# A change to a kernel

A Trainium2 kernel in Tile for eight cores. Each change is traced through the code before it is run; then its result is given, and at the end why.

## The inputs

From the reference program:

~~~python
D_MODEL = 1024
BATCH = 1
SEQ = 1024
DEPTH = 1
N_MIXERS = 2
EXPAND = 2
BRANCH = EXPAND * D_MODEL
EPS = 1e-6
DA_HEAD = 64
DA_HEADS = BRANCH // (2 * DA_HEAD)
DA_VDIM = 2 * DA_HEAD
Q_BLOCK = 128
S5_GROUP = 16
S5_GROUPS = BRANCH // S5_GROUP
S5_STATE = 64
S5_CHUNK = 128
DT_MIN = 1e-3
DT_MAX = 1e-1
kernel_name = "hybrid_diffattn_s5_gated"
_drawn_inputs = setup_float32
def setup_float32(seed: int = 0) -> dict:
    key = jax.random.key(0)
    ks = jax.random.split(key, 32)
    nrm = jax.random.normal
    f32 = jnp.float32
    D, E, G, P, C = D_MODEL, BRANCH, S5_GROUPS, S5_STATE, S5_GROUP
    inp = {}
    inp['x'] = nrm(ks[0], (BATCH, SEQ, D), f32)
    inp['l0_norm_g'] = 1.0 + 0.02 * nrm(ks[1], (D,), f32)
    inp['l0_w_in'] = nrm(ks[2], (D, 4 * E), f32) * D ** -0.5
    inp['l0_q_norm_g'] = 1.0 + 0.02 * nrm(ks[3], (DA_HEAD,), f32)
    inp['l0_k_norm_g'] = 1.0 + 0.02 * nrm(ks[4], (DA_HEAD,), f32)
    inp['l0_lam_q1'] = 0.1 * nrm(ks[5], (DA_HEAD,), f32)
    inp['l0_lam_k1'] = 0.1 * nrm(ks[6], (DA_HEAD,), f32)
    inp['l0_lam_q2'] = 0.1 * nrm(ks[7], (DA_HEAD,), f32)
    inp['l0_lam_k2'] = 0.1 * nrm(ks[8], (DA_HEAD,), f32)
    inp['l0_head_norm_g'] = 1.0 + 0.02 * nrm(ks[9], (DA_VDIM,), f32)
    inp['l0_w_out'] = nrm(ks[10], (E, D), f32) * E ** -0.5
    inp['l1_norm_g'] = 1.0 + 0.02 * nrm(ks[11], (D,), f32)
    inp['l1_w_in'] = nrm(ks[12], (D, 2 * E), f32) * D ** -0.5
    n = jnp.arange(P, dtype=f32)
    inp['l1_lam_re'] = -0.5 + 0.01 * nrm(ks[13], (G, P), f32)
    inp['l1_lam_im'] = jnp.pi * n[None, :] + 0.01 * nrm(ks[14], (G, P), f32)
    inp['l1_log_dt'] = jax.random.uniform(ks[15], (G,), f32, math.log(DT_MIN), math.log(DT_MAX))
    inp['l1_b_re'] = nrm(ks[16], (G, P, C), f32) * (2.0 * C) ** -0.5
    inp['l1_b_im'] = nrm(ks[17], (G, P, C), f32) * (2.0 * C) ** -0.5
    inp['l1_c_re'] = nrm(ks[18], (G, C, P), f32) * (2.0 * P) ** -0.5
    inp['l1_c_im'] = nrm(ks[19], (G, C, P), f32) * (2.0 * P) ** -0.5
    inp['l1_d'] = 1.0 + 0.1 * nrm(ks[20], (E,), f32)
    inp['l1_w_glu'] = nrm(ks[21], (E, E), f32) * E ** -0.5
    inp['l1_b_glu'] = 0.01 * nrm(ks[22], (E,), f32)
    inp['l1_w_out'] = nrm(ks[23], (E, D), f32) * E ** -0.5
    return inp
def setup_float32(seed=0):
    import zlib
    import numpy as np
    out = dict(_drawn_inputs(seed))
    spreads = {}
    factors = {'l0_norm_g': 3.065,
     'l0_q_norm_g': 5.629,
     'l0_k_norm_g': 7.119,
     'l0_lam_q1': 8.0,
     'l0_lam_k2': 3.383,
     'l0_head_norm_g': 5.855}
    for name, (base, spread) in spreads.items():
        noise = np.random.default_rng([zlib.crc32(name.encode()), seed]).standard_normal(out[name].shape)
        drawn = base * np.exp(spread * noise) if base else spread * noise
        out[name] = __import__('jax').numpy.asarray(drawn.astype(out[name].dtype))
    for name, factor in factors.items():
        out[name] = (out[name] * factor).astype(out[name].dtype)
    return out
def setup_inputs():
    return {k: jnp.asarray(v).astype(jnp.bfloat16) for k, v in setup_float32(0).items()}
~~~

## The kernel

This version passes the check below.

~~~python
import numpy as np
from concourse import mybir
import concourse.bass as bass
F32 = mybir.dt.float32
BF16 = mybir.dt.bfloat16
F16 = mybir.dt.float16
ALU = mybir.AluOpType
AF = mybir.ActivationFunctionType
AX = mybir.AxisListType
S = 1024
D = 1024
NT = 8
NEG = -1.0e30
EPS = 1e-6
PHASES = [[4, 5, 6, 7], [2, 3], [0, 1]]
def input_shard_spec():
    return {}
def kernel(tc, ins, outs):
    nc = tc.nc
    out = outs[0]
    x = ins["x"][0]
    w_in, w_out = ins["l0_w_in"], ins["l0_w_out"]
    slopes = (2.0 ** (-8.0 * np.arange(1, 17) / 16)).astype(np.float32).reshape(8, 2)
    slopes_t = nc.inline_tensor(slopes, name="slopes_tab")
    ident_t = nc.inline_tensor(np.eye(128, dtype=np.float16), name="ident_tab")
    from contextlib import ExitStack
    with ExitStack() as st:
        cst = st.enter_context(tc.sbuf_pool(name="cst", bufs=1))
        big = st.enter_context(tc.sbuf_pool(name="big", bufs=1))
        wk = st.enter_context(tc.sbuf_pool(name="wk", bufs=2))
        sm = st.enter_context(tc.sbuf_pool(name="sm", bufs=4))
        ps_proj = st.enter_context(tc.psum_pool(name="ps_proj", bufs=2))
        ps_s = st.enter_context(tc.psum_pool(name="ps_s", bufs=2))
        ps_t = st.enter_context(tc.psum_pool(name="ps_t", bufs=1))
        ps_o = st.enter_context(tc.psum_pool(name="ps_o", bufs=1))
        nc.scalar.preload_act_table_set("natural_log_exp_and_others")
        pid = nc.sync.partition_id()
        pid_a = nc.scalar.partition_id()
        pid_g = nc.gpsimd.partition_id()
        xT = big.tile([128, 8, S], BF16, name="xT")
        xt = []
        wq = [big.tile([128, 4, 512], BF16, name="wq%d" % i) for i in range(2)]
        wv = big.tile([128, 8, 512], BF16, name="wv")
        w_v = w_in[:, :].rearrange("(kt p) c -> p kt c", p=128)
        for hf in range(2):
            for j in range(2):
                nc.scalar.dma_start(out=wq[hf][:, :, j * 256:(j + 1) * 256],
                                    in_=w_v[:, hf * 4:(hf + 1) * 4, bass.ds(pid_a * 256 + 2048 * j, 256)])
        for t in range(NT):
            nc.sync.dma_start_transpose(out=xT[:, :, t * 128:(t + 1) * 128], in_=x[t * 128:(t + 1) * 128, :])
            xt.append(wk.tile([128, D], BF16, name="xt", bufs=3))
            nc.sync.dma_start(out=xt[t][:], in_=x[t * 128:(t + 1) * 128, :])
            if t == 3:
                for j in range(2):
                    nc.sync.dma_start(out=wv[:, :, j * 256:(j + 1) * 256],
                                      in_=w_v[:, :, bass.ds(pid * 256 + 2048 * (j + 2), 256)])
        g_sb = cst.tile([128, 8], BF16, name="g_sb")
        qg = cst.tile([128, 1], BF16, name="qg")
        kg = cst.tile([128, 1], BF16, name="kg")
        hg = cst.tile([128, 1], BF16, name="hg")
        lamv = cst.tile([128, 4, 64], BF16, name="lamv")
        slp = cst.tile([128, 2], F32, name="slp")
        ident = cst.tile([128, 128], F16, name="ident")
        nc.gpsimd.dma_start(out=g_sb[:], in_=ins["l0_norm_g"][:].rearrange("(kt p) -> p kt", p=128))
        nc.gpsimd.dma_start(out=ident[:], in_=ident_t[:, :])
        for m in range(2):
            nc.gpsimd.dma_start(out=qg[m * 64:(m + 1) * 64, :], in_=ins["l0_q_norm_g"][:].unsqueeze(1))
            nc.gpsimd.dma_start(out=kg[m * 64:(m + 1) * 64, :], in_=ins["l0_k_norm_g"][:].unsqueeze(1))
        nc.gpsimd.dma_start(out=slp[:], in_=slopes_t[bass.ds(pid_g, 1), :].to_broadcast([128, 2]))
        for n, nm in enumerate(("l0_lam_q1", "l0_lam_k1", "l0_lam_q2", "l0_lam_k2")):
            nc.gpsimd.dma_start(out=lamv[:, n, :], in_=ins[nm][:].unsqueeze(0).to_broadcast([128, 64]))
        nc.gpsimd.dma_start(out=hg[:], in_=ins["l0_head_norm_g"][:].unsqueeze(1))
        wo = big.tile([128, 16, D], BF16, name="wo")
        for q in range(4):
            nc.sync.dma_start(out=wo[:, q * 4:(q + 1) * 4, :],
                              in_=w_out[q * 512:(q + 1) * 512, :].rearrange("(kt p) c -> p kt c", p=128))
        xo = []
        for n, tl in enumerate(PHASES):
            nT = len(tl)
            M = 16 * nT
            ng, N = 128 // M, 8 * M
            xp = big.tile([128, N], BF16, name="xo%d" % n)
            for g in range(ng):
                for j, t in enumerate(tl):
                    nc.sync.dma_start(out=xp[g * M + j * 16:g * M + (j + 1) * 16, :],
                                      in_=x[bass.ds(pid * 16 + t * 128, 16), g * N:(g + 1) * N])
            xo.append(xp)
        ramp = wk.tile([128, 1024], F32, name="sb", bufs=4)
        nc.gpsimd.iota(ramp[:], pattern=[[1, S]], base=-896, channel_multiplier=0, allow_small_or_imprecise_dtypes=True)
        bias = cst.tile([128, 2, S], F32, name="bias")
        gk = cst.tile([128, 1], F32, name="gk")
        hg8 = cst.tile([128, 1], F32, name="hg8")
        ld = cst.tile([128, 2], F32, name="ld")
        lj = cst.tile([128, 64], F32, name="lj")
        le = cst.tile([128, 2], F32, name="le")
        nlam = cst.tile([128, 1], F32, name="nlam")
        wf = big.tile([128, 8, 512], F16, name="wf")
        wg = big.tile([128, 8, 512], F16, name="wg")
        g32 = cst.tile([128, 8], F32, name="g32")
        nc.vector.tensor_copy(out=g32[:], in_=g_sb[:])
        for kt in range(8):
            src = wq[kt // 4][:, kt % 4, :]
            if kt % 4 == 3:
                nc.scalar.mul(out=wf[:, kt, :], in_=src, mul=g32[:, kt:kt + 1])
            else:
                nc.vector.tensor_scalar_mul(out=wf[:, kt, :], in0=src, scalar1=g32[:, kt:kt + 1])
        nc.vector.tensor_mul(out=gk[:], in0=qg[:], in1=kg[:])
        nc.vector.tensor_scalar_mul(out=gk[:], in0=gk[:], scalar1=0.125)
        for h in range(2):
            nc.gpsimd.tensor_scalar(out=bias[:, h, :], in0=ramp[:], scalar1=slp[:, h:h + 1], scalar2=0.0,
                                    op0=ALU.mult, op1=ALU.add)
            nc.gpsimd.affine_select(out=bias[:, h, 896:], in_=bias[:, h, 896:], pattern=[[-1, 128]],
                                    compare_op=ALU.is_ge, fill=NEG, base=0, channel_multiplier=1)
        for kt in range(8):
            nc.gpsimd.tensor_scalar(out=wg[:, kt, :], in0=wv[:, kt, :], scalar1=g32[:, kt:kt + 1], scalar2=0.0,
                                    op0=ALU.mult, op1=ALU.add)
        QT = big.tile([128, 2, S], F16, name="QT")
        KT = big.tile([128, 2, S], F16, name="KT")
        V = big.tile([128, NT, 256], F16, name="V")
        ZR = [big.tile([128, 4, 256], F32, name="ZR%d" % i) for i in range(2)]
        rall = big.tile([128, NT], F32, name="rall")
        def project_qk(t):
            ts = slice(t * 128, (t + 1) * 128)
            qk = ps_proj.tile([128, 512], F32, name="pj")
            for kt in range(8):
                nc.tensor.matmul(qk[:], lhsT=xT[:, kt, ts], rhs=wf[:, kt, :], start=kt == 0, stop=kt == 7)
            sq = wk.tile([128, 512], F32, name="sq")
            nc.scalar.activation(sq[:], qk[:], AF.Square)
            junk = wk.tile([128, D], BF16, name="xsq", bufs=1)
            ssx = sm.tile([128, 1], F32, name="ssx")
            nc.scalar.activation(junk[:], xt[t][:], AF.Square, accum_out=ssx[:])
            cat = sm.tile([128, 9], F32, name="cat")
            em = sm.tile([128, 1], F32, name="em")
            ss8 = sm.tile([128, 8], F32, name="ss8")
            nc.vector.tensor_scalar(out=cat[:, 8:9], in0=ssx[:], scalar1=1.0 / D, scalar2=EPS, op0=ALU.mult, op1=ALU.add)
            nc.vector.tensor_scalar_mul(out=em[:], in0=cat[:, 8:9], scalar1=EPS)
            nc.vector.tensor_reduce(out=ss8[:], in_=sq[:].rearrange("p (g d) -> p g d", g=8), axis=AX.X, op=ALU.add)
            nc.vector.tensor_scalar(out=cat[:, 0:8], in0=ss8[:], scalar1=1.0 / 64, scalar2=em[:], op0=ALU.mult, op1=ALU.add)
            lnc = sm.tile([128, 9], F32, name="lnc")
            rst = sm.tile([128, 9], F32, name="rst")
            nc.scalar.activation(lnc[:], cat[:], AF.Ln)
            nc.scalar.activation(rst[:], lnc[:], AF.Exp, scale=-0.5)
            nc.gpsimd.tensor_copy(out=rall[:, t:t + 1], in_=rst[:, 8:9])
            qkn = wk.tile([128, 512], F16, name="qkn", bufs=1)
            nc.vector.tensor_tensor(out=qkn[:].rearrange("p (g d) -> p g d", g=8), in0=qk[:].rearrange("p (g d) -> p g d", g=8),
                                    in1=rst[:, 0:8].unsqueeze(2).to_broadcast([128, 8, 64]), op=ALU.mult)
            tp = ps_t.tile([128, 1024], F16, name="tp")
            for u in range(4):
                nc.tensor.transpose(tp[:, u * 128:(u + 1) * 128], qkn[:, u * 128:(u + 1) * 128], ident[:])
            nc.scalar.copy(out=QT[:, :, ts], in_=tp[:, 0:256].rearrange("p (h q) -> p h q", h=2))
            nc.vector.tensor_scalar_mul(out=KT[:, :, ts], in0=tp[:, 256:512].rearrange("p (h q) -> p h q", h=2), scalar1=gk[:])
        def project_vz(t):
            ts = slice(t * 128, (t + 1) * 128)
            vz = ps_proj.tile([128, 512], F32, name="pj")
            for kt in range(8):
                nc.tensor.matmul(vz[:], lhsT=xT[:, kt, ts], rhs=wg[:, kt, :], start=kt == 0, stop=kt == 7)
            nc.scalar.mul(out=V[:, t, :], in_=vz[:, 0:256], mul=rall[:, t:t + 1])
            nc.vector.tensor_scalar(out=ZR[t // 4][:, t % 4, :], in0=vz[:, 256:512], scalar1=rall[:, t:t + 1], scalar2=-40.0,
                                    op0=ALU.mult, op1=ALU.max)
        def gates(b):
            e1 = wk.tile([128, 4, 256], F32, name="e1", bufs=1)
            nc.scalar.activation(e1[:], ZR[b][:], AF.Exp, scale=-1.0)
            nc.scalar.activation(e1[:], e1[:], AF.Ln, bias=1.0)
            nc.scalar.activation(e1[:], e1[:], AF.Exp, scale=-1.0)
            nc.gpsimd.tensor_tensor(out=ZR[b][:], in0=ZR[b][:], in1=e1[:], op=ALU.mult)
        state = {}
        def front(i):
            kl = 128 * (i + 1)
            qs = slice(i * 128, (i + 1) * 128)
            ls = sm.tile([128, 2, 2], F32, name="ls")
            Ws = []
            for h in range(2):
                P = []
                sp = [ps_s.tile([128, 1024], F32, name="sp") for m in range(2)]
                for c0 in range(0, kl, 512):
                    c1 = min(kl, c0 + 512)
                    for m in range(2):
                        ms = slice(m * 64, (m + 1) * 64)
                        nc.tensor.matmul(sp[m][:, c0:c1], lhsT=QT[ms, h, qs], rhs=KT[ms, h, c0:c1], start=True, stop=True)
                for m in range(2):
                    sb = wk.tile([128, 1024], F32, name="sb", bufs=4)
                    nm = sm.tile([128, 1], F32, name="nm")
                    nc.vector.tensor_tensor_reduce(out=sb[:, :kl], in0=sp[m][:, :kl], in1=bias[:, h, S - kl:], scale=-1.0,
                                                   scalar=3.0e38, op0=ALU.add, op1=ALU.min, accum_out=nm[:])
                    p = wk.tile([128, 1024], F16, name="p%d" % m, bufs=3)
                    nc.scalar.activation(p[:, :kl], sb[:, :kl], AF.Exp, scale=-1.0, bias=nm[:], accum_out=ls[:, h, m:m + 1])
                    P.append(p)
                cf = sm.tile([128, 1], F32, name="cf")
                nc.vector.reciprocal(out=cf[:], in_=ls[:, h, 1:2])
                nc.vector.scalar_tensor_tensor(out=cf[:], in0=ls[:, h, 0:1], scalar=nlam[:], in1=cf[:], op0=ALU.mult, op1=ALU.mult)
                W = wk.tile([128, 1024], F16, name="W", bufs=3)
                if i <= 1:
                    nc.vector.scalar_tensor_tensor(out=W[:, :kl], in0=P[1][:, :kl], scalar=cf[:], in1=P[0][:, :kl],
                                                   op0=ALU.mult, op1=ALU.add)
                else:
                    nc.gpsimd.tensor_scalar(out=P[1][:, :kl], in0=P[1][:, :kl], scalar1=cf[:], scalar2=0.0, op0=ALU.mult, op1=ALU.add)
                    nc.gpsimd.tensor_tensor(out=W[:, :kl], in0=P[1][:, :kl], in1=P[0][:, :kl], op=ALU.add)
                Ws.append(W)
            state[i] = (ls, Ws)
        def back(i, dst):
            kl = 128 * (i + 1)
            ls, Ws = state.pop(i)
            po = ps_o.tile([128, 256], F32, name="po")
            for h in range(2):
                W = Ws[h]
                tp = ps_t.tile([128, 1024], F16, name="tp")
                for kb in range(i + 1):
                    nc.tensor.transpose(tp[:, kb * 128:(kb + 1) * 128], W[:, kb * 128:(kb + 1) * 128], ident[:])
                WT = wk.tile([128, 1024], F16, name="WT")
                if h == 0 and i % 2 == 0:
                    nc.scalar.copy(out=WT[:, :kl], in_=tp[:, :kl])
                else:
                    nc.vector.tensor_copy(out=WT[:, :kl], in_=tp[:, :kl])
                for kb in range(i + 1):
                    nc.tensor.matmul(po[:, h * 128:(h + 1) * 128], lhsT=WT[:, kb * 128:(kb + 1) * 128],
                                     rhs=V[:, kb, h * 128:(h + 1) * 128], start=kb == 0, stop=kb == i)
            so = sm.tile([128, 2], F32, name="so")
            jo = wk.tile([128, 128], F32, name="jo", bufs=1)
            for h in range(2):
                nc.scalar.activation(jo[:], po[:, h * 128:(h + 1) * 128], AF.Square, accum_out=so[:, h:h + 1])
            e2 = sm.tile([128, 2], F32, name="e2")
            nc.vector.scalar_tensor_tensor(out=e2[:], in0=ls[:, :, 0], scalar=EPS, in1=ls[:, :, 0], op0=ALU.mult, op1=ALU.mult)
            nc.vector.scalar_tensor_tensor(out=e2[:], in0=so[:], scalar=1.0 / 128, in1=e2[:], op0=ALU.mult, op1=ALU.add)
            nc.scalar.activation(e2[:], e2[:], AF.Ln)
            nc.scalar.activation(e2[:], e2[:], AF.Exp, scale=-0.5)
            for h in range(2):
                nc.vector.scalar_tensor_tensor(out=dst[:, h * 128:(h + 1) * 128], in0=po[:, h * 128:(h + 1) * 128],
                                               scalar=e2[:, h:h + 1], in1=ZR[i // 4][:, i % 4, h * 128:(h + 1) * 128],
                                               op0=ALU.mult, op1=ALU.mult)
        groups = [list(range(8))]
        ov = out[0] if len(out.shape) == 3 else out[:, :]
        def finish_phase(n, o_p):
            tl = PHASES[n]
            nT = len(tl)
            M = 16 * nT
            ng, N = 128 // M, 8 * M
            og = big.tile([M, 8, 256], F16, name="og%d" % n)
            with tc.collective(replica_groups=groups, shared_outs=[og[:]], sems=1) as cc:
                (recv,) = cc.sems
                inc = cc.remote_dma_broadcast_einops(og[:], o_p[:], remote_sem=recv, rearrange="R (S a) t c -> S (t a) R c")
                cc.wait_inc(recv, inc, acquire=[og[:]])
            oT = big.tile([128, 16, M], F16, name="oT%d" % n)
            per = min(16, 1024 // M)
            for b in range(16 // per):
                tp = ps_t.tile([128, 1024], F16, name="tp")
                for u in range(per):
                    kt = b * per + u
                    nc.tensor.transpose(tp[:, u * M:(u + 1) * M], og[:, kt // 2, (kt % 2) * 128:(kt % 2 + 1) * 128], ident[:M, :M])
                nc.vector.tensor_scalar_mul(out=oT[:, b * per:(b + 1) * per, :],
                                            in0=tp[:, :per * M].rearrange("p (u q) -> p u q", u=per), scalar1=hg8[:])
            pr = ps_proj.tile([128, 512], F32, name="pj")
            for kt in range(16):
                for g in range(ng):
                    nc.tensor.matmul(pr[g * M:(g + 1) * M, :N], lhsT=oT[:, kt, :], rhs=wo[:, kt, g * N:(g + 1) * N],
                                     start=kt == 0, stop=kt == 15)
            mine = big.tile([128, N], BF16, name="mine%d" % n)
            nc.vector.tensor_tensor(out=mine[:], in0=pr[:, :N], in1=xo[n][:], op=ALU.add)
            every = big.tile([128, ng * nT, N], BF16, name="every%d" % n)
            with tc.collective(replica_groups=groups, shared_outs=[every[:]], sems=1) as cc:
                (recv,) = cc.sems
                inc = cc.remote_dma_broadcast_einops(every[:], mine[:], remote_sem=recv, repeat="R (g a) f -> S (R a) g f",
                                                     sizes={"a": 16})
                cc.wait_inc(recv, inc, acquire=[every[:]])
            for g in range(ng):
                nc.sync.dma_start(out=ov[tl[0] * 128:(tl[0] + nT) * 128, g * N:(g + 1) * N].rearrange("(t p) f -> p t f", p=128),
                                  in_=every[:, g * nT:(g + 1) * nT, :])
        for t in range(NT):
            project_qk(t)
        nc.vector.tensor_scalar_mul(out=hg8[:], in0=hg[:], scalar1=0.8)
        for n in range(2):
            nc.vector.tensor_tensor_reduce(out=lj[:], in0=lamv[:, 2 * n, :], in1=lamv[:, 2 * n + 1, :], scale=1.0,
                                           scalar=0.0, op0=ALU.mult, op1=ALU.add, accum_out=ld[:, n:n + 1])
        nc.scalar.activation(le[:], ld[:], AF.Exp)
        nc.vector.scalar_tensor_tensor(out=nlam[:], in0=le[:, 1:2], scalar=-0.2, in1=le[:, 0:1],
                                       op0=ALU.add, op1=ALU.subtract)
        order = [t for tl in PHASES for t in reversed(tl)]
        front(order[0])
        for t in range(0, 4):
            project_vz(t)
        gates(0)
        for t in range(4, 8):
            project_vz(t)
        gates(1)
        k = 0
        for n, tl in enumerate(PHASES):
            o_p = big.tile([128, len(tl), 256], F16, name="o_p%d" % n)
            for t in reversed(tl):
                k += 1
                if k < NT:
                    front(order[k])
                back(t, o_p[:, t - tl[0], :])
            finish_phase(n, o_p)
~~~

## The check

Each version is built for the chip and then run in the instruction-level simulator with its race detector on. The run must end, and the outputs must be finite and agree with the reference within bounds. A version can fail by a data race, a semaphore race, a deadlock, NaN or inf, wrong values, a read of memory that it has not written, or a refusal by the build. The simulator fills memory that was never written with NaN and refuses most reads of bytes that still belong to an earlier tile. Tile gives a tile its slot at its first write; tiles of one tag take their slots in the order in which the code first writes them, while other ready work may be reordered; a deadlock over slots is found when the kernel is built.

## Change 1, to the kernel above

~~~diff
--- before.py
+++ after.py
@@ -33,7 +33,6 @@
         ps_s = st.enter_context(tc.psum_pool(name="ps_s", bufs=2))
         ps_t = st.enter_context(tc.psum_pool(name="ps_t", bufs=1))
         ps_o = st.enter_context(tc.psum_pool(name="ps_o", bufs=1))
-        nc.scalar.preload_act_table_set("natural_log_exp_and_others")
         pid = nc.sync.partition_id()
         pid_a = nc.scalar.partition_id()
         pid_g = nc.gpsimd.partition_id()
@@ -46,14 +45,22 @@
             for j in range(2):
                 nc.scalar.dma_start(out=wq[hf][:, :, j * 256:(j + 1) * 256],
                                     in_=w_v[:, hf * 4:(hf + 1) * 4, bass.ds(pid_a * 256 + 2048 * j, 256)])
-        for t in range(NT):
-            nc.sync.dma_start_transpose(out=xT[:, :, t * 128:(t + 1) * 128], in_=x[t * 128:(t + 1) * 128, :])
+        nc.scalar.preload_act_table_set("natural_log_exp_and_others")
+        def load_x(t):
             xt.append(wk.tile([128, D], BF16, name="xt", bufs=3))
             nc.sync.dma_start(out=xt[t][:], in_=x[t * 128:(t + 1) * 128, :])
-            if t == 3:
-                for j in range(2):
-                    nc.sync.dma_start(out=wv[:, :, j * 256:(j + 1) * 256],
-                                      in_=w_v[:, :, bass.ds(pid * 256 + 2048 * (j + 2), 256)])
+        def load_xT(t):
+            nc.sync.dma_start_transpose(out=xT[:, :, t * 128:(t + 1) * 128], in_=x[t * 128:(t + 1) * 128, :])
+        load_xT(0)
+        load_xT(1)
+        load_x(0)
+        load_x(1)
+        for t in range(2, NT):
+            load_xT(t)
+            load_x(t)
+        for j in range(2):
+            nc.sync.dma_start(out=wv[:, :, j * 256:(j + 1) * 256],
+                              in_=w_v[:, :, bass.ds(pid * 256 + 2048 * (j + 2), 256)])
         g_sb = cst.tile([128, 8], BF16, name="g_sb")
         qg = cst.tile([128, 1], BF16, name="qg")
         kg = cst.tile([128, 1], BF16, name="kg")
@@ -117,7 +124,7 @@
         QT = big.tile([128, 2, S], F16, name="QT")
         KT = big.tile([128, 2, S], F16, name="KT")
         V = big.tile([128, NT, 256], F16, name="V")
-        ZR = [big.tile([128, 4, 256], F32, name="ZR%d" % i) for i in range(2)]
+        ZR = [big.tile([128, 4, 256], F16, name="ZR%d" % i) for i in range(2)]
         rall = big.tile([128, NT], F32, name="rall")
         def project_qk(t):
             ts = slice(t * 128, (t + 1) * 128)
@@ -167,8 +174,8 @@
         def front(i):
             kl = 128 * (i + 1)
             qs = slice(i * 128, (i + 1) * 128)
-            ls = sm.tile([128, 2, 2], F32, name="ls")
-            Ws = []
+            ls = sm.tile([128, 2, 2], F32, name="ls", bufs=8)
+            Ws, Ps = [], []
             for h in range(2):
                 P = []
                 sp = [ps_s.tile([128, 1024], F32, name="sp") for m in range(2)]
@@ -185,15 +192,18 @@
                     p = wk.tile([128, 1024], F16, name="p%d" % m, bufs=3)
                     nc.scalar.activation(p[:, :kl], sb[:, :kl], AF.Exp, scale=-1.0, bias=nm[:], accum_out=ls[:, h, m:m + 1])
                     P.append(p)
-                cf = sm.tile([128, 1], F32, name="cf")
-                nc.vector.reciprocal(out=cf[:], in_=ls[:, h, 1:2])
-                nc.vector.scalar_tensor_tensor(out=cf[:], in0=ls[:, h, 0:1], scalar=nlam[:], in1=cf[:], op0=ALU.mult, op1=ALU.mult)
-                W = wk.tile([128, 1024], F16, name="W", bufs=3)
-                if i <= 1:
-                    nc.vector.scalar_tensor_tensor(out=W[:, :kl], in0=P[1][:, :kl], scalar=cf[:], in1=P[0][:, :kl],
+                Ps.append(P)
+            cf = sm.tile([128, 2], F32, name="cf")
+            nc.vector.reciprocal(out=cf[:], in_=ls[:, :, 1])
+            nc.vector.scalar_tensor_tensor(out=cf[:], in0=ls[:, :, 0], scalar=nlam[:], in1=cf[:], op0=ALU.mult, op1=ALU.mult)
+            for h in range(2):
+                P = Ps[h]
+                W = big.tile([128, kl], F16, name="W%d%d" % (i, h)) if i < 4 else wk.tile([128, 1024], F16, name="W", bufs=3)
+                if i == 4:
+                    nc.vector.scalar_tensor_tensor(out=W[:, :kl], in0=P[1][:, :kl], scalar=cf[:, h:h + 1], in1=P[0][:, :kl],
                                                    op0=ALU.mult, op1=ALU.add)
                 else:
-                    nc.gpsimd.tensor_scalar(out=P[1][:, :kl], in0=P[1][:, :kl], scalar1=cf[:], scalar2=0.0, op0=ALU.mult, op1=ALU.add)
+                    nc.gpsimd.tensor_scalar(out=P[1][:, :kl], in0=P[1][:, :kl], scalar1=cf[:, h:h + 1], scalar2=0.0, op0=ALU.mult, op1=ALU.add)
                     nc.gpsimd.tensor_tensor(out=W[:, :kl], in0=P[1][:, :kl], in1=P[0][:, :kl], op=ALU.add)
                 Ws.append(W)
             state[i] = (ls, Ws)
@@ -229,16 +239,23 @@
                                                op0=ALU.mult, op1=ALU.mult)
         groups = [list(range(8))]
         ov = out[0] if len(out.shape) == 3 else out[:, :]
-        def finish_phase(n, o_p):
-            tl = PHASES[n]
-            nT = len(tl)
-            M = 16 * nT
-            ng, N = 128 // M, 8 * M
-            og = big.tile([M, 8, 256], F16, name="og%d" % n)
+        dims = []
+        for tl in PHASES:
+            M = 16 * len(tl)
+            dims.append((tl, len(tl), M, 128 // M, 8 * M))
+        o_ps = [big.tile([128, d[1], 256], F16, name="o_p%d" % n) for n, d in enumerate(dims)]
+        ogs = [big.tile([d[2], 8, 256], F16, name="og%d" % n) for n, d in enumerate(dims)]
+        mines = [big.tile([128, d[4]], BF16, name="mine%d" % n) for n, d in enumerate(dims)]
+        everys = [big.tile([128, d[3] * d[1], d[4]], BF16, name="every%d" % n) for n, d in enumerate(dims)]
+        def send(n):
+            og = ogs[n]
             with tc.collective(replica_groups=groups, shared_outs=[og[:]], sems=1) as cc:
                 (recv,) = cc.sems
-                inc = cc.remote_dma_broadcast_einops(og[:], o_p[:], remote_sem=recv, rearrange="R (S a) t c -> S (t a) R c")
+                inc = cc.remote_dma_broadcast_einops(og[:], o_ps[n][:], remote_sem=recv, rearrange="R (S a) t c -> S (t a) R c")
                 cc.wait_inc(recv, inc, acquire=[og[:]])
+        def proj(n):
+            tl, nT, M, ng, N = dims[n]
+            og = ogs[n]
             oT = big.tile([128, 16, M], F16, name="oT%d" % n)
             per = min(16, 1024 // M)
             for b in range(16 // per):
@@ -253,19 +270,21 @@
                 for g in range(ng):
                     nc.tensor.matmul(pr[g * M:(g + 1) * M, :N], lhsT=oT[:, kt, :], rhs=wo[:, kt, g * N:(g + 1) * N],
                                      start=kt == 0, stop=kt == 15)
-            mine = big.tile([128, N], BF16, name="mine%d" % n)
-            nc.vector.tensor_tensor(out=mine[:], in0=pr[:, :N], in1=xo[n][:], op=ALU.add)
-            every = big.tile([128, ng * nT, N], BF16, name="every%d" % n)
+            nc.vector.tensor_tensor(out=mines[n][:], in0=pr[:, :N], in1=xo[n][:], op=ALU.add)
+        def gather(n):
+            tl, nT, M, ng, N = dims[n]
+            every = everys[n]
             with tc.collective(replica_groups=groups, shared_outs=[every[:]], sems=1) as cc:
                 (recv,) = cc.sems
-                inc = cc.remote_dma_broadcast_einops(every[:], mine[:], remote_sem=recv, repeat="R (g a) f -> S (R a) g f",
+                inc = cc.remote_dma_broadcast_einops(every[:], mines[n][:], remote_sem=recv, repeat="R (g a) f -> S (R a) g f",
                                                      sizes={"a": 16})
                 cc.wait_inc(recv, inc, acquire=[every[:]])
             for g in range(ng):
                 nc.sync.dma_start(out=ov[tl[0] * 128:(tl[0] + nT) * 128, g * N:(g + 1) * N].rearrange("(t p) f -> p t f", p=128),
                                   in_=every[:, g * nT:(g + 1) * nT, :])
-        for t in range(NT):
-            project_qk(t)
+        def bk(i):
+            n = [i in tl for tl in PHASES].index(True)
+            back(i, o_ps[n][:, i - PHASES[n][0], :])
         nc.vector.tensor_scalar_mul(out=hg8[:], in0=hg[:], scalar1=0.8)
         for n in range(2):
             nc.vector.tensor_tensor_reduce(out=lj[:], in0=lamv[:, 2 * n, :], in1=lamv[:, 2 * n + 1, :], scale=1.0,
@@ -273,20 +292,33 @@
         nc.scalar.activation(le[:], ld[:], AF.Exp)
         nc.vector.scalar_tensor_tensor(out=nlam[:], in0=le[:, 1:2], scalar=-0.2, in1=le[:, 0:1],
                                        op0=ALU.add, op1=ALU.subtract)
-        order = [t for tl in PHASES for t in reversed(tl)]
-        front(order[0])
+        for t in range(NT):
+            project_qk(t)
+            if 2 <= t < 6:
+                front(t - 2)
+        front(7)
         for t in range(0, 4):
             project_vz(t)
         gates(0)
+        front(6)
         for t in range(4, 8):
             project_vz(t)
         gates(1)
-        k = 0
-        for n, tl in enumerate(PHASES):
-            o_p = big.tile([128, len(tl), 256], F16, name="o_p%d" % n)
-            for t in reversed(tl):
-                k += 1
-                if k < NT:
-                    front(order[k])
-                back(t, o_p[:, t - tl[0], :])
-            finish_phase(n, o_p)
+        front(5)
+        bk(7)
+        front(4)
+        for t in (6, 5, 4):
+            bk(t)
+        send(0)
+        bk(3)
+        bk(2)
+        send(1)
+        proj(0)
+        bk(1)
+        bk(0)
+        send(2)
+        gather(0)
+        proj(1)
+        gather(1)
+        proj(2)
+        gather(2)
~~~

### Trace

1. Hunks in order.
 - The table preload moves behind the four scalar-queue loads of `wq`.
 - The `xT` transposes and `xt` loads become helpers, called as transposes 0 and 1, loads 0 and 1, then pairs. `wv` loads come after all of them.
 - `ZR` becomes F16.
 - In `front`, `ls` gets eight slots, both heads' `P` are made first, `cf` becomes [128, 2], `W` for i < 4 goes into `big` under its own name, and the i == 4 branch uses VectorE.
 - `finish_phase` splits into `send`, `proj` and `gather`, with `o_ps`, `ogs`, `mines`, `everys` made up front from `dims`.
 - The `nlam`/`hg8` code moves ahead of the projections, and the driver order is rewritten.

2. Loads. `xt` has three slots, so `load_x(3)` needs the Square of `project_qk(0)` finished, which stands later in the code. That needs `xT` columns 0 to 127, `wf` and `g_sb`, none behind tile 3 of `xt`. Likewise `load_x(7)` needs `project_qk(4)`, which needs `load_xT(4)`, issued earlier. `wv` is one `big` tile needing no recycled slot. Could `wg` on GpSimd, waiting for `wv`, block GpSimd's `W` work, hence `p` slots, hence ScalarE's later Squares? Such a ring needs the `wg` instructions fixed ahead of unrelated ready GpSimd work, or `wv` fixed behind `load_x(7)`. Neither is a data or slot dependency, and other ready work may be reordered, so the dependency graph has no cycle there. All plain transposes come from the sync queue, so they are one stream.

3. Early constants. `nlam` is written from `le`, from `ld`, from `lamv`, all in code before `project_qk(0)`, and the first reader is `front(0)`. `hg8` reads `hg`, loaded earlier. `front(0)` runs after `project_qk(2)`, and `front(3)` after `project_qk(5)`. Front i reads `QT` and `KT` up to column 128(i+1), all written by then. `front(7)` follows all eight.

4. `ls`. The front order is 0, 1, 2, 3, 7, 6, 5, then `bk(7)`, then 4. Seven `ls` tiles are live before `bk(7)`, and the eighth fits too. With four slots this would have needed the reverse order, but `bufs=8` is set. `ls[:, :, 1]` and `ls[:, :, 0]` are [128, 2] with step 2. `cf` is written by the reciprocal and then updated in place by VectorE, with Tile ordering the dependence. Head h reads `cf[:, h:h + 1]`, a legal F32 per-partition scalar.

5. Slots of `W`, three, in first-write order 7h0, 7h1, 6h0, 6h1, 5h0, 5h1, 4h0, 4h1. The first three fill the pool. 6h1 needs the transposes of 7h0 in `bk(7)`, written after `front(5)`. Does `bk(7)` need `front(6)` or `front(5)`? It reads `W` 7, `V`, `ZR[1]`, and takes `tp`, `WT`, `po`. Earlier `tp` users are only `project_qk`; no front takes `tp`. So it can run ahead. 5h0 takes 7h1's slot. 5h1 takes 6h0's, freed in `bk(6)`. 4h0 takes 6h1's. 4h1 takes 5h0's, freed by the first half of `bk(5)`, which needs only 5h0 there; the second half needs 5h1, already placed. The chain ends.

6. Slots of `p0` and `p1`, three each, now with both heads held together. For `front(0)` two slots go. `front(1)` h0 takes the third, and h1 waits for `W` 0h0, whose destination is a private `big` tile. For 7, 6, 5: 6h1 waits for `W` 7h0 written; 5h0 for `W` 7h1; 5h1 for `W` 6h0, which has the third `W` slot and needs only `cf` of front 6. 4h0 waits for `W` 6h1, so for `bk(7)`; 4h1 waits for `W` 5h0, again for `bk(7)`. No front needs three `P` of one tag at once, and no backward edge reaches a later front. `sb` (four) and `sp` (two) drain as `P` drains.

7. PSUM. `ps_proj` takes 2 banks, `ps_s` 2 tiles of 4096 bytes so 4 banks, `ps_t` 1, `ps_o` 1: 8 in all, unaltered. `po` groups for h = 0 and 1 follow one another in one bank. The second start clears bits, not data, as the Trainium skill's PSUM page says, and h = 0 is finished by then. In `proj`, the interleaved groups lie on whole quadrants (M = 64 or 32), so their starts do not clear each other's bits.

8. SBUF, in bytes per partition with 32-byte rounding.
 - `cst`: 9,568.
 - `big` up to `wg`: `xT` 16,384, `wq` 8,192, `wv` 8,192, `wo` 32,768, `xo` 2,048, `wf` and `wg` 16,384: 83,968.
 - `QT`, `KT`, `V` 12,288, `ZR` 4,096, `rall` 32: 100,384.
 - `og` 12,288, `oT` 4,096, `mine` 2,048, `every` 16,384, `o_p` 4,096: 139,296.
 - Named `W`: 2 × 2 × (128 + 256 + 384 + 512) = 5,120, so `big` is 144,416.
 - `wk`: 6,144 + 16,384 + 4,096 + 2,048 + 1,024 + 4,096 + 12,288 + 6,144 + 4,096 + 512 = 56,832.
 - `sm`: 896 + 768 + 256 = 1,920.

 The total is 212,736. The Trainium skill's SBUF page gives 224 KiB less 16 KiB, that is 212,992, as about what is usable. It fits by a narrow margin. `ZR` in F16 returns 4,096 of the 5,120 spent. Unseen small builder reservations are the only risk, and the printed lines show none.

9. F16 `ZR`. VectorE writes max(z·r, −40) as F16, and `gates` expands e^40 in F32 `e1`, where the range is ample. The product SiLU is in F16 range, and its rounding matches the F16 of `o_p`. `back` reads one PSUM input and one SBUF input. GpSimd touches only SBUF.

10. GpSimd route for i ≤ 1. `P[1]` times `cf` is rounded to F16. `cf` is a ratio of sums (each between 1 and at most 256 here) times `nlam`, far below 65,504. The other fronts used this route before, except that i = 4 now takes VectorE.

11. Tail. `dims` is (tl, nT, M, ng, N), so `ogs` uses d[2] = M, `mines` d[4] = N, `everys` d[3]·d[1] = 8 by N: the former shapes. `bk(i)` finds n and writes `o_ps[n]` at i − `PHASES[n][0]`: 7 to index 3, 4 to 0, 3 to 1, 0 to 0. `send(0)` follows 7, 6, 5, 4; `send(1)` follows 3, 2; `send(2)` follows 1, 0. `proj(n)` follows `send(n)`, and `gather(n)` follows `proj(n)`. Buffers differ by phase and each collective has its own `recv` with `wait_inc` acquiring its output. All cores issue the same order, so interleaving phases makes no ring of waits.

12. Gate data: `bk(3)` reads `ZR[0]`, completed by `gates(0)`; `bk(7)` reads `ZR[1]` after `gates(1)`; `V` is complete after `project_vz(7)`. `wg` waits on `wv` by Tile's tracking.

13. Weighing: no fault is established. The riskiest new access is the slot of `W` for 6h1 and 5h1, closed by `bk(7)` and `bk(6)` needing no later front; next is the narrow space margin of step 8. The forecast is a pass, with a build refusal over slots or space as the remaining doubt.

Verdict before the run: it passes the check (chance of passing: 80 in 100).

### Result

The version passed the check.

## Why change 1 passed

A near version deadlocked:

~~~text
concourse.bass_interp.DeadlockException: Deadlock detected!
Tile ls_704 (needed by I-715, InstActivation from kernel.py::193) is waiting for a slot of tag 'ls' (without tag= or offset=, a tile's tag is its name) of pool 'sm' (bufs=4); all of that tag's slots are held by ls_377, ls_450, ls_523, ls_596.
Tile sp_812 (needed by I-814, InstMatmult from kernel.py::186) is waiting for a slot of tag 'sp' (without tag= or offset=, a tile's tag is its name) of pool 'ps_s' (bufs=2); all of that tag's slots are held by sp_796, sp_797.
[cut]
~~~

From that version to this one:

~~~diff
--- before.py
+++ after.py
@@ -175,5 +175,5 @@
             kl = 128 * (i + 1)
             qs = slice(i * 128, (i + 1) * 128)
-            ls = sm.tile([128, 2, 2], F32, name="ls")
+            ls = sm.tile([128, 2, 2], F32, name="ls", bufs=8)
             Ws, Ps = [], []
             for h in range(2):
~~~

The weakest place is the slots of `ls`, because the new driver runs `front` for 0, 1, 2 and 3 long before their backs. Each `ls` tile stays in use until `bk(i)` has read `ls[:, :, 0]`. Before `bk(7)` the code has run seven fronts, and `front(4)` makes the eighth. `ls = sm.tile([128, 2, 2], F32, name="ls", bufs=8)` gives each its own slot, so no front waits for a back over `ls`; the later fronts still wait for `bk(7)` and `bk(6)` over `W`.

The near version lacks only `bufs=8`. Its message shows the four slots held by `ls_377, ls_450, ls_523, ls_596` and `ls_704` waiting. The first four `ls` tiles in code order are those of fronts 0 to 3, and the fifth is that of front 7. Freeing a slot needs one of `bk(3)` to `bk(0)`. Their `tp` and `po` tiles follow those of `bk(7)` in the code, and a tag is first written in code order. `bk(7)` needs the `W` of front 7, whose Exp writes `ls`, so the ring closes. The wait of `sp_812` is likely a consequence: with the Exps held, `sb` fills and `sp` does not drain.

The deciding rule is slots by tag in code order; it comes from the check's text and the message. In the kernel before the change only one further front came between a front and its `back`, so four slots sufficed.

On a chip. No chip run of this version is shown, and a pass in the simulator leaves that open.

The trace in hindsight. Step 4 decided it: eight `ls` tiles, eight slots, with seven live before `bk(7)`. It names the four-slot risk but does not follow it to the ring through `bk(7)` and `tp`. No step on which the verdict rests proved false. Step 2 overstates one need: the Square that frees an `xt` slot reads only `xt[t]`, so by data it needs neither `xT` nor `wf` nor `g_sb`; its conclusion stands.

The recount agrees: `W` and `p` slot chains in steps 5 and 6, eight PSUM banks, and 212,736 bytes against about 208 KiB, a narrow margin.

Step 2 leaned on scheduler freedom for GpSimd, and step 8 on there being no unseen builder reservation. The built and completed run settles both for this program. Step 10 gives no value for `nlam`; the simulator run covers these inputs only. Step 11's collectives rest on `wait_inc`, which holds later users of the acquired buffers.

To carry over. When a driver is reordered so that producers run far ahead of their consumers, count for each tag the tiles live at once in the new order. Compare that count with `bufs`, and follow who must free a slot through the other tags' code order.
